# Two-layer encoder with gated delta-rule scan, rotary attention and spatial gating

A Trainium2 kernel in Tile, and a series of changes to it. Each change is traced through the code, then its result is given.

The kernel streams weight slabs through `raw`, splits them into `whi` and `wlo`, and multiplies them with split activations (those in `hT_h` and `hT_l` for the groups of `wi0`) into four `acc` banks per group. Between the parts of a projection, `sub()` advances generators in the lanes `front`, `back` and `side`; a positive yield spends credit, and a negative yield waits a number of units. In `back`, `batch()` solves 32×32 triangular blocks in `M` and `W`, `merge()` forms the off-diagonal blocks, and `scan()` runs the two-direction recurrence from `u_d`. Tiles share slots by tag, with eight in `big`; the keys in `done` order the tracing, and the framework derives semaphores from reads and writes of each tile, DRAM tiles included.

## The inputs

The reference program's inputs, by name, type and shape:

~~~text
x: float32 [1, 512, 2048]
norm0_g: float32 [1, 2048]
w_in0: float32 [1, 2048, 6688]
conv0_w: float32 [1, 5, 3072]
a_log0: float32 [1, 2, 8]
dt_bias0: float32 [1, 2, 8]
a_onorm_g0: float32 [1, 128]
b_qnorm_g0: float32 [1, 128]
b_knorm_g0: float32 [1, 128]
w_out0: float32 [1, 2048, 2048]
norm1_g: float32 [1, 2048]
w_in1: float32 [1, 2048, 6144]
c_ln_g1: float32 [1, 2048]
c_ln_b1: float32 [1, 2048]
c_ws1: float32 [1, 16, 128, 128]
c_bs1: float32 [1, 16, 128]
w_out1: float32 [1, 2048, 2048]
~~~

## The kernel

This version passes the check below. Parts that the changes do not touch are left out, as marked.

~~~python
from contextlib import ExitStack
import concourse.bass as bass
import concourse.tile as tile
from concourse import mybir
from concourse.masks import make_identity
from concourse._compat import with_exitstack
F32 = mybir.dt.float32
F32R = mybir.dt.float32r
AF = mybir.ActivationFunctionType
ALU = mybir.AluOpType
AX = mybir.AxisListType
P = 128
D = 2048
T = 512
NT = T // P
KT = D // P
H = 8
C = 64
NC = T // C
EPS = 1e-6
RSQ = 128.0 ** -0.5
@with_exitstack
def encoder(ctx: ExitStack, tc: tile.TileContext, x, norm0_g, w_in0, conv0_w, a_log0, dt_bias0,
# ... lines 24 to 29 left out
    sb = ctx.enter_context(tc.tile_pool(name="sb", bufs=1))
    ps = ctx.enter_context(tc.tile_pool(name="ps", bufs=1, space=bass.MemoryType.PSUM))
    dr = ctx.enter_context(tc.tile_pool(name="dr", bufs=1, space=bass.MemoryType.DRAM))
    n_ = [0]
    def uid(s):
        n_[0] += 1
        return f"{s}_{n_[0]}"
    def big(s, shape, dt=F32):
        return sb.tile(shape, dt, tag="big", bufs=8, name=uid(s))
    def m4(s, shape, dt=F32):
        return sb.tile(shape, dt, tag="m4", bufs=6, name=uid(s))
    def st(s, shape, dt=F32):
        return sb.tile(shape, dt, tag="st", bufs=12, name=uid(s))
    def tiny(s, shape):
        return sb.tile(shape, F32, tag="tiny", bufs=8, name=uid(s))
    def acc(s="acc"):
        return ps.tile([P, 512], F32, tag="acc", bufs=4, name=uid(s))
    def aux(s="aux"):
        return ps.tile([P, 512], F32, tag="aux", bufs=2, name=uid(s))
    def chain(s="chain"):
        return ps.tile([P, 512], F32, tag="chain", bufs=2, name=uid(s))
    def cst(s, shape, dt=F32):
        return sb.tile(shape, dt, tag=s, bufs=1, name=s)
    mm = nc.tensor.matmul
    ident = cst("ident", [P, P])
    make_identity(nc, ident)
    nhalf = cst("nhalf", [P, 16])
    nc.gpsimd.memset(nhalf, -0.5)
    ones = cst("ones", [P, P])
    nc.gpsimd.memset(ones, 1.0)
    def rsqrt(o, i):
        nc.gpsimd.tensor_tensor(o, i, nhalf[: i.shape[0], : i.shape[1]], op=ALU.pow)
    def transpose(o, i, k=P):
        nc.tensor.transpose(out=o, in_=i, identity=ident[:k, :k])
    al_d = dr.tile([3, 16, T], F32, name="al_d")
    kv_d = dr.tile([T, 2, 1024], F32, name="kv_d")
    g1_d = dr.tile([2, H, 4, C, C], F32, name="g1_d")
    g2_d = dr.tile([2, H, 4, C, C], F32, name="g2_d")
    u_d = dr.tile([P, 2, C * C], F32, name="u_d")
    e_d = dr.tile([3, P, 1024], F32, name="e_d")
    o_d = dr.tile([2, T, 1024], F32, name="o_d")
    ag_d = dr.tile([T, 1024], F32, name="ag_d")
    bg_d = dr.tile([H, P, T], F32, name="bg_d")
    bq_d = dr.tile([T, 1024], F32, name="bq_d")
    bk_d = dr.tile([T, 256], F32, name="bk_d")
    yb_d = dr.tile([H, P, T], F32, name="yb_d")
    x1_d = dr.tile([T, D], F32, name="x1_d")
    class Lane:
        def __init__(self, width):
            self.todo, self.credit, self.width = [], 0.0, width
        def add(self, gen, par=False, first=False):
            self.todo.insert(0 if first else len(self.todo), [gen, 0, par])
        def active(self):
            n = 1
            while n < min(self.width, len(self.todo)) and self.todo[n][2] and self.todo[n - 1][2]:
                n += 1
            return self.todo[:n]
        def busy(self):
            return any(z[1] <= 1 for z in self.active())
        def run(self, budget, w=1.0):
            for z in self.active():
                z[1] -= w
            self.credit = min(self.credit + budget, 1.0)
            while self.credit > 0:
                z = next((z for z in self.active() if z[1] < 0.35), None)
                if z is None:
                    self.credit = min(self.credit, 0.0)
                    return
                try:
                    c = next(z[0])
                except StopIteration:
                    self.todo.remove(z)
                    continue
                if c < 0:
                    z[1] = -c
                else:
                    self.credit -= c
        def drain(self):
            while self.todo:
                self.run(1.0)
    RATE = 0.42
    RATES = {'V0': 0.44, 'K1': 0.36, 'BG0': 0.44, 'BQ0': 0.46, 'A1': 0.4, 'Q1': 0.38, 'K0': 0.38}
    ST = [1, 4, 6, 9, 11, 14]
    front, back, side = Lane(2), Lane(4), Lane(1)
    done, pend = set(), []
    def spill(dst, src, wait=4, eng=None):
        pend.append([wait, dst, src, eng or nc.sync])
    def stored(key, wait=4):
        pend.append([wait, None, key, None])
    def tick(w=1.0):
        for z in pend:
            z[0] -= w
        while pend and pend[0][0] < 0.35:
            _, dst, src, eng = pend.pop(0)
            if dst is None:
                done.add(src)
            else:
                eng.dma_start(dst, src)
    def sub(w, dve):
        dve *= w
        tick(w)
        if front.busy() and back.busy():
            f = 0.75 if ("scan", 1) in done else 0.35 if len(front.todo) <= 4 else 0.45 if "W" in done else 0.55
            front.run(f * dve, w)
            back.run((1.0 - f) * dve, w)
        else:
            front.run(dve, w)
            back.run(dve, w)
        side.run(1.0, w)
    groups = []
    def group(name, w, c0, n, tr=False):
        groups.append((name, w, c0, n, tr))
    group("A2", wi0, 3776, 352)
    for nm, c0 in (("K0", 1024), ("K1", 1536), ("Q0", 0), ("Q1", 512)):
        group(nm, wi0, c0, 512, True)
    cols_of = {"V0": (2048, 512, True), "V1": (2560, 512, True), "A0": (3072, 352, False), "A1": (3424, 352, False),
               "BQ0": (4128, 512, False), "BQ1": (4640, 512, False), "BKV": (5152, 512, False)}
    ORD = "V0 BQ0 V1 BQ1 BKV A0 A1".split()
    for nm in ORD:
        group(nm, wi0, *cols_of[nm])
    for nm, c0 in (("BG0", 5664), ("BG1", 6176)):
        group(nm, wi0, c0, 512, True)
    for j in range(4):
        group(f"O{j}", wo0, j * 512, 512)
# ... lines 154 to 158 left out
    for j in range(4):
        group(f"R{j}", wo1, j * 512, 512)
    slabs = [(gi, q) for gi in range(len(groups)) for q in range(KT // 2)]
    raws, splits = {}, {}
    LOOK = 2
    def load_raw(qi):
        if qi >= len(slabs) or qi in raws:
            return
        gi, q = slabs[qi]
        _, w, c0, n, _ = groups[gi]
        raw = sb.tile([P, 2, 512], F32, tag="raw", bufs=3, name=uid("raw"))
        nc.sync.dma_start(raw[:, :, :n], w[q * 256:(q + 1) * 256, c0:c0 + n].rearrange("(a p) c -> p a c", p=P))
        raws[qi] = raw
    def split(i):
        if i >= 2 * len(slabs) or i in splits:
            return
        qi, a = divmod(i, 2)
        n = groups[slabs[qi][0]][3]
        raw = raws[qi]
        hi = sb.tile([P, 512], F32R, tag="whi", bufs=LOOK + 1, name=uid("whi"))
        lo = sb.tile([P, 512], F32R, tag="wlo", bufs=LOOK + 1, name=uid("wlo"))
        nc.scalar.copy(hi[:, :n], raw[:, a, :n])
        nc.vector.tensor_sub(lo[:, :n], raw[:, a, :n], hi[:, :n].bitcast(F32))
        splits[i] = (hi, lo)
        if a == 0:
            load_raw(qi + 2)
    pos = [0]
    wrm = cst("wrm", [P, 1])
    def warm(func):
        nc.scalar.activation(wrm, nhalf[:, 0:1], func)
    def proj(name, act, evac, first=None, late=None, func=None, tail=None):
        i0 = pos[0]
        nm, _, _, n, tr = groups[i0 // KT]
        assert nm == name, (nm, name)
        banks = [acc() for _ in range(4)]
        half = chain() if tail is not None else None
        rate = RATES.get(name, RATE) if i0 < 14 * KT else 0.45
        def part(i, b):
# ... lines 197 to 206 left out
        def part_(i, b, bank, cs):
# ... lines 208 to 216 left out
            else:
                mm(pt, lhsT=ah[:, s], rhs=hi[:, cs], start=f, stop=False)
                mm(pt, lhsT=ah[:, s], rhs=lo[:, cs], start=False, stop=False)
                mm(pt, lhsT=al[:, s], rhs=hi[:, cs], start=False, stop=l)
        tl = LOOK + 1 if tail is not None else 0
        for i in range(i0, i0 + KT - tl):
            for z in range(LOOK + 1 if i else 1):
                split(i + z)
            if late is not None and i == i0 + 10:
                late()
            if func is not None and i == i0 + 12:
                warm(func)
            for b in range(4):
                if first is not None and (b == 2 or i == 0 and b == 1):
                    next(first, None)
                part(i, b)
                sub(n / 512, rate)
            splits.pop(i)
        if tl:
            ks = range(i0 + KT - tl, i0 + KT)
            for i in ks:
                split(i)
            for b in range(4):
                for i in ks:
                    part(i, b)
        pos[0] = i0 + KT
    hT_h = [big("hTh", [P, 8, T], F32R) for _ in range(2)]
    hT_l = [big("hTl", [P, 8, T], F32R) for _ in range(2)]
    xts = [big("xt", [P, 2, D]) for _ in range(2)]
    rows = st("rows", [P, P])
    cvr = st("cvr", [P, P])
    def load_x(c0, n):
        for i in range(2):
            nc.sync.dma_start(xts[i][:, :, c0:c0 + n],
                              x2[i * 256:(i + 1) * 256, c0:c0 + n].rearrange("(t p) c -> p t c", p=P))
    for qi in range(2):
        raws[qi] = sb.tile([P, 2, 512], F32, tag="raw", bufs=3, name=uid("raw"))
    def load_half(k):
        _, w, c0, n, _ = groups[0]
        nc.scalar.dma_start(raws[k // 2][:, k % 2, :n], w[k * P:(k + 1) * P, c0:c0 + n])
    nc.scalar.dma_start(rows[0:16], norm0_g[0].rearrange("(k p) -> k p", p=P))
    for k in range(4):
        load_x(k * P, P)
# ... lines 260 to 265 left out
    load_x(1536, 512)
    nc.gpsimd.dma_start(rows[16:32], norm1_g[0].rearrange("(k p) -> k p", p=P))
    nc.gpsimd.dma_start(rows[32:48], c_bs1[0])
    nc.gpsimd.dma_start(rows[48:49], a_onorm_g0[0:1, :])
    nc.gpsimd.dma_start(cvr[0:120], conv0_w[0].rearrange("j (b p) -> (j b) p", p=P))
    cols = cst("cols", [P, 33])
    taps = cst("taps", [P, 120])
    gcol = cst("gcol", [P, 16])
    ssx = cst("ssx", [P, NT, 4])
    rs0 = cst("rs0", [P, NT])
    rs0B = cst("rs0B", [P, T])
    def x_turn(k):
        pt = chain("xk") if k % 2 else aux("xk")
        for t in range(NT):
            transpose(pt[:, t * P:(t + 1) * P], xts[t // 2][:, t % 2, k * P:(k + 1) * P])
        g = gcol[:, k:k + 1]
        hi = hT_h[k // 8][:, k % 8, :]
        nc.scalar.activation(hi, pt, AF.Copy, scale=g)
        nc.vector.scalar_tensor_tensor(hT_l[k // 8][:, k % 8, :], pt, g, hi.bitcast(F32), ALU.mult, ALU.subtract)
    def x_sq(q, t):
        jk = m4("jk", [P, 512])
        nc.scalar.activation(jk, xts[t // 2][:, t % 2, q * 512:(q + 1) * 512], AF.Square, accum_out=ssx[:, t, q:q + 1])
    def busy_pe(n):
        pt = aux("idle")
        for _ in range(n):
            mm(pt[:, 0:P], lhsT=ones, rhs=ones, start=True, stop=True)
    AHEAD = 2
    busy_pe(5)
    pc = chain("pc")
    transpose(pc[:, 0:16], rows[0:16, :], 16)
    nc.vector.tensor_copy(gcol, pc[:, 0:16])
    busy_pe(2)
    split(0)
    x_turn(0)
    busy_pe(4)
    def start():
        x_turn(1)
        split(1)
        yield
        x_sq(0, 0)
        for k in range(1, KT):
            if k + AHEAD - 1 < KT:
                x_turn(k + AHEAD - 1)
            x_sq(k // 4, k % 4)
            if k < KT - 1:
                yield
        nc.vector.tensor_reduce(rs0, ssx, AX.X, ALU.add)
        nc.vector.tensor_scalar(rs0, rs0, 1.0 / D, EPS, ALU.mult, ALU.add)
        rsqrt(rs0, rs0)
        yield
        pcol = aux()
        transpose(pcol[:, 0:49], rows[0:49, :], 49)
        transpose(pcol[:, 128:248], cvr[0:120, :], 120)
        nc.vector.tensor_copy(cols, pcol[:, 16:49])
        nc.vector.tensor_copy(taps, pcol[:, 128:248])
        yield
    def norm_row():
        dg = st("dg0", [P, NT, P])
        for t in range(NT):
            nc.vector.tensor_scalar(dg[:, t, :], ident, rs0[:, t:t + 1], None, ALU.mult)
        yield -3
        pt = aux()
        for t in range(NT):
            mm(pt[:, t * P:(t + 1) * P], lhsT=ones, rhs=dg[:, t, :], start=True, stop=True)
        nc.scalar.copy(rs0B, pt)
        yield 0.5
    def act_in(hs, ls):
        def f(k):
            return hs[k // 8][:, k % 8, :], ls[k // 8][:, k % 8, :]
        return f
    act0 = act_in(hT_h, hT_l)
    al_ps = []
    def evac_ag(c0, n):
        def f(t, pt):
            na = min(n, 1024 - c0)
            s = st("ag", [P, 352])
            nc.scalar.activation(s[:, :na], pt[:, :na], AF.Silu, scale=rs0[:, t:t + 1])
            spill(ag_d[t * P:(t + 1) * P, c0:c0 + na], s[:, :na])
            if n > na:
                if not al_ps:
                    al_ps.append(st("al", [P, NT, 64]))
                    nc.gpsimd.memset(al_ps[0], 0.0)
                nc.vector.tensor_scalar(al_ps[0][:, t, :].rearrange("p (g z) -> p g z", g=2)[:, :, 0:16],
# ... lines 349 to 353 left out
    sstat = cst("sstat", [P, H, NT])
    def conv_silu(kind, blk, s, dst):
        v = st("cv", [P, T])
        tp = lambda j: taps[:, j * 24 + blk:j * 24 + blk + 1]
        nc.scalar.activation(v, s, AF.Copy, scale=tp(2))
        yield -1
# ... lines 360 to 364 left out
        yield -2
        if kind == "v":
            nc.scalar.activation(dst, v, AF.Silu)
        else:
            nc.scalar.activation(dst, v.rearrange("p (c e i) -> p c e i", e=2, i=C), AF.Silu)
    def sumsq(src, h, z):
        nc.scalar.activation(z.rearrange("p (c e i) -> p c e i", e=2, i=C), src, AF.Square)
        yield -3
        pt = aux("ssq")
        for t in range(NT):
            transpose(pt[:, t * P:(t + 1) * P], z[:, t * P:(t + 1) * P])
        nc.vector.tensor_reduce(sstat[:, h, :], pt.rearrange("p (t d) -> p t d", t=NT), AX.X, ALU.add)
        yield 0.6
    def spill_nat(src4, j, h):
        yield -3
        pt = aux()
        for t in range(NT):
            transpose(pt[:, t * P:(t + 1) * P], src4(t))
        s = st("nat", [P, NT, P])
        nc.scalar.copy(s, pt.rearrange("p (t d) -> p t d", t=NT))
        yield -5
        nc.sync.dma_start(kv_d[:, j, h * P:(h + 1) * P].rearrange("(t p) d -> p t d", p=P), s)
    def force(key):
        n = 0
        while key not in done:
            n += 1
            assert n < 3000, key
            tick()
            front.run(1.0)
            back.run(1.0)
            side.run(1.0)
    def until(*keys):
        while not all(k in done for k in keys):
            yield -1
    def conv_gen(kind, g, b, s):
        h = g * 4 + b
        yield from conv_gen_(kind, g, b, s)
        done.add((kind, h))
    def conv_gen_(kind, g, b, s):
        h = g * 4 + b
        if kind == "v":
# ... lines 406 to 413 left out
        else:
            flat = kqT[g][:, b].rearrange("p c i -> p (c i)")
            yield from spill_nat(lambda t: flat[:, t * 256 + 64:t * 256 + 192], 0, h)
    def evac_conv(kind, g):
        def f(b, pt):
            s = st("cs", [P, T])
            nc.vector.tensor_mul(s, pt, rs0B)
            front.add(conv_gen(kind, g, b, s), True)
        return f
    def evac_bg(g):
        def f(b, pt):
            s = st("bg", [P, T])
            nc.vector.tensor_mul(s, pt, rs0B)
            spill(bg_d[g * 4 + b], s)
        return f
    def kq_chunk(h, c):
        return kqT[h // 4][:, h % 4, 2 * c:2 * c + 2, :].rearrange("p a i -> p (a i)")
# ... lines 431 to 435 left out
    def batch():
# ... lines 437 to 508 left out
        B = 32
# ... lines 510 to 512 left out
        for z, (r0, k0) in enumerate(blks):
# ... lines 514 to 517 left out
            if z < 2:
                nc.gpsimd.affine_select(out=dq, in_=dq, pattern=[[1, B], [-1, B]], compare_op=ALU.is_ge,
                                        fill=-1e30, base=0, channel_multiplier=0)
            dqs.append((dq, row, col))
            yield 1.15
        yield -6
# ... lines 524 to 526 left out
        M = big("M", [P, 4, B, B])
# ... lines 528 to 539 left out
        nc.vector.tensor_mul(c3, rk, egl)
        f, b = slice(0, 64), slice(64, 128)
        nc.vector.tensor_mul(rowM[f], beta[f], rk[f])
        nc.vector.tensor_copy(rowM[b], rk[b])
# ... lines 544 to 551 left out
        W = big("W", [P, 4, B, B])
        nc.gpsimd.memset(W[:, 0:2], 0.0)
        nc.gpsimd.affine_select(out=W[:, 0:2], in_=W[:, 0:2], pattern=[[0, 2], [1, B], [-1, B]],
                                compare_op=ALU.not_equal, fill=1.0, base=0, channel_multiplier=0)
        nc.scalar.copy(M[64:128, 3].rearrange("p j i -> p i j"), M[64:128, 2])
        spill(e_d[0, 0:64], M[0:64, 2].rearrange("p a b -> p (a b)"))
        spill(e_d[0, 64:128], M[64:128, 3].rearrange("p a b -> p (a b)"))
        prs = st("pr", [P, 2, 256])
        for j in range(B - 1):
# ... lines 561 to 566 left out
            yield 0.2 + m * n / 340.0
        f, b = slice(0, 64), slice(64, 128)
        brow = lambda q, z: beta[q, z * B:z * B + B].unsqueeze(2).to_broadcast([64, B, B])
        nc.vector.tensor_tensor(W[b, 1], W[b, 1], brow(b, 1), op=ALU.mult)
        nc.vector.tensor_tensor(W[f, 0], W[f, 0], beta[f, 0:B].unsqueeze(1).to_broadcast([64, B, B]), op=ALU.mult)
        flat = lambda z, r: W[r, z].rearrange("p a b -> p (a b)")
        nc.gpsimd.dma_start(e_d[1, b], flat(0, b))
        done.add("W")
        yield 1.2
        yield -2
        nc.scalar.copy(W[f, 3].rearrange("p j i -> p i j"), W[f, 1])
        nc.scalar.copy(W[b, 3].rearrange("p j i -> p i j"), W[b, 1])
        yield -2
        um = u_d[:, 0, :].rearrange("p (j i) -> p j i", i=C)
        h0, h1 = slice(0, B), slice(B, C)
        nc.gpsimd.dma_start(e_d[1, f], flat(3, f))
        nc.gpsimd.dma_start(e_d[2, f], flat(0, f))
        nc.gpsimd.dma_start(e_d[2, b], flat(3, b))
        fl = lambda t, z, q: t[:, z].rearrange("p a b -> p (a b)")[:, q * 512:q * 512 + 512]
        back.add(merge(0, (fl(M, 2, 0), fl(M, 2, 1), fl(M, 3, 0)), um[f, 0:B, B:C]), True, True)
        back.add(merge(1, (fl(W, 0, 0), fl(W, 0, 1), fl(W, 3, 0)), um[b, B:C, 0:B]), True, True)
        back.add(chunk_a(dqs, blks), True)
        nc.scalar.copy(W[f, 2].rearrange("p j i -> p i j"), W[f, 0])
        nc.vector.tensor_tensor(M[f, 1], W[f, 3], brow(f, 1), op=ALU.mult)
        nc.vector.tensor_tensor(M[b, 0], W[b, 0], brow(b, 0), op=ALU.mult)
        dd = st("dd", [P, 4, 2, C])
        tabs = ((c1, c1S, 1), (eg, c2S, 0), (c3, c3S, 0), (rk, rkS, 0))
        for i, (src, _, _) in enumerate(tabs):
            nc.vector.tensor_copy(dd[:, i], src.unsqueeze(1).to_broadcast([P, 2, C]))
        done.add("dd")
        yield 2.0
        yield -2
        pt = aux()
        for i in range(4):
            transpose(pt[:, i * P:(i + 1) * P], dd[:, i].rearrange("p a b -> p (a b)"))
        cT = st("cT", [P, 4, P])
        nc.scalar.copy(cT, pt.rearrange("p (i a) -> p i a", i=4))
        yield -3
        for dst, src in ((um[f, h0, h0], W[f, 2]), (um[f, h1, h1], M[f, 1]), (um[b, h0, h0], M[b, 0]),
                         (um[b, h1, h1], W[b, 1])):
            nc.gpsimd.dma_start(dst, src)
        for i, (_, dst, sw) in enumerate(tabs):
            cv = cT[:, i].rearrange("p (d e h c) -> p d e c h", d=2, e=2, h=H)
            for hf in range(2):
                e = hf ^ sw
                r = slice(hf * 64, hf * 64 + 64)
                nc.vector.tensor_copy(dst[r, e::2, :], cv[r, 0, e])
                nc.vector.tensor_copy(dst[r, 1 - e::2, :][:, ::-1, :], cv[r, 1, e])
            yield 0.4
        done.add("tabs")
    def chunk_a(dqs, blks):
        B = 32
        f, b = slice(0, 64), slice(64, 128)
        yield from until("G2")
        ua = u_d[:, 1, :].rearrange("p (j i) -> p j i", i=C)
        at = [((slice(k0, k0 + B), slice(r0, r0 + B)), (slice(r0, r0 + B), slice(k0, k0 + B))) for r0, k0 in blks]
        gqs = {}
        def gq_load(z):
            gqs[z] = m4("gq", [P, B, B])
            for d in range(2):
                nc.gpsimd.dma_start(gqs[z][d * 64:d * 64 + 64], g2_d[:, :, :, at[z][d][0], at[z][d][1]].rearrange(
                    "e h c j i -> (e h c) j i"))
        gq_load(0)
        yield from until("dd")
        gq_load(1)
        yield -10
        for z in range(3):
            gq, dq = gqs[z], dqs[z][0]
            nc.vector.tensor_tensor(gq[f], gq[f], dq[f].rearrange("p a b -> p b a"), op=ALU.mult)
            yield 1.15
            nc.vector.tensor_tensor(gq[b], gq[b], dq[b], op=ALU.mult)
            yield 1.15
            if z == 0:
                gq_load(2)
            for d, q in enumerate((f, b)):
                spill(ua[q, at[z][d][0], at[z][d][1]], gq[q])
            if z == 0:
                yield -3
        stored("A2")
        yield from until("A2", "tabs")
        back.add(scan())
        back.add(attention())
        side.add(queries())
    def merge(d, eb, dst):
        yield -4
        for w in (1, 0, 2):
            src = e_d[w, d * 64:d * 64 + 64, :].rearrange("q x -> (q x)").rearrange("(g p i) -> p g i", p=P, i=32)
            nc.gpsimd.dma_start(eb[w].rearrange("p (g i) -> p g i", i=32), src)
            yield -2
        yield -14
        src = eb[1]
        for w in range(2):
            pt = chain("mg")
            for g in range(16):
                gs = slice(g * 32, g * 32 + 32)
                for m in range(4):
                    r = slice(m * 32, m * 32 + 32)
                    mm(pt[r, gs], lhsT=eb[2 * w][r, gs], rhs=src[r, gs], start=True, stop=True)
                if g % 4 == 3:
                    yield -1
            z = eb[w]
            nc.scalar.activation(z, pt, AF.Copy, scale=(-1.0 if w else 1.0))
            src = z
            yield -2
        yield -2
        dv = dst.rearrange("(g m) j i -> m j g i", m=4)
        for m in range(4):
            nc.gpsimd.dma_start(dv[m], src[m * 32:m * 32 + 32].rearrange("p (g i) -> p g i", i=32))
        done.add(("T", d))
    def gram(dst, kind):
        for h in range(H):
            yield from until(("k", h), (kind, h))
            kv = kqT[h // 4][:, h % 4].rearrange("p (c e) i -> p c e i", e=4)
            pt = aux("gm")
            for c in range(4):
                for e in range(2):
                    kk = kv[:, c, 1 + e, :]
                    mm(pt[e * C:(e + 1) * C, c * C:(c + 1) * C], lhsT=kk, rhs=kk if kind == "k" else kv[:, c, 3 * e, :],
                       start=True, stop=True)
            s = st("G", [P, 4, C])
            nc.scalar.copy(s, pt[:, 0:256].rearrange("p (c z) -> p c z", c=4))
            for e in range(2):
                spill(dst[e, h].rearrange("c j i -> j c i"), s[e * C:(e + 1) * C])
            yield 0.6
        stored(("g", kind))
        yield from until(("g", kind))
    def gram_q():
        yield from gram(g2_d, "q")
        nc.vector.tensor_scalar(eps_o, sstat, EPS, P * EPS, ALU.add, ALU.mult)
        done.add("G2")
    def scan():
        S = m4("S", [P, 4, 2, P])
        VD = m4("VD", [P, 4, 2, P])
        nc.gpsimd.memset(VD, 0.0)
        TA = [m4("TA", [P, 2, 4, P]) for _ in range(2)]
        for z in TA:
            nc.gpsimd.memset(z, 0.0)
        uv = u_d.rearrange("(d e h c) w (j i) -> d e c w j h i", d=2, e=2, h=H, i=C)
        steps = [(g, s) for g in range(2) for s in range(NC)]
        slab = {}
        def halves(s):
            pf = s % 2
            return s, NC - 1 - s, slice(pf * 64, pf * 64 + 64), slice(64 - pf * 64, 128 - pf * 64)
        def load(it):
            if it >= len(steps):
                return
            g, s = steps[it]
            cf, cb, rf, rb = halves(s)
            ta = TA[it % 2]
            kv = m4("kv", [P, 2, 512])
            for d, c, r in ((0, cf, rf), (1, cb, rb)):
                for w in range(2):
                    nc.sync.dma_start(ta[r, w, :, r], uv[d, c % 2, c // 2, w][:, g * 4:g * 4 + 4, :])
                nc.sync.dma_start(kv[r], kv_d[c * C:(c + 1) * C, :, g * 512:(g + 1) * 512])
            slab[it] = (ta, kv, st("ob", [P, 4, P]))
        def s1(it, b):
            g, s = steps[it]
            cf, cb, rf, rb = halves(s)
            ta, kv, ob = slab[it]
            h = g * 4 + b
            hs = slice(b * P, (b + 1) * P)
            pt = chain("sc")
            wk = st("wk", [P, 3, P])
            R = wk[:, 0, :]
            if s == 0:
                nc.vector.tensor_scalar(R, kv[:, 1, hs], -1.0, None, ALU.mult)
            else:
                mm(pt[:, 0:128], lhsT=kq_chunk(h, cf), rhs=S[:, b, 0, :], start=True, stop=True)
                mm(pt[:, 128:256], lhsT=kq_chunk(h, cb), rhs=S[:, b, 1, :], start=True, stop=True)
                nc.vector.scalar_tensor_tensor(R[rf], pt[rb, 0:128], c1S[rb, s, h:h + 1], kv[rf, 1, hs],
                                               ALU.mult, ALU.subtract)
                nc.vector.scalar_tensor_tensor(R[rb], pt[rf, 128:256], c1S[rf, s, h:h + 1], kv[rb, 1, hs],
                                               ALU.mult, ALU.subtract)
            return pt, wk
        def s2(it, b, pt, wk):
            g, s = steps[it]
            cf, cb, rf, rb = halves(s)
            ta, kv, ob = slab[it]
            h = g * 4 + b
            mm(pt[:, 256:384], lhsT=ta[:, 0, b, :], rhs=wk[:, 0, :], start=True, stop=True)
            nc.scalar.activation(wk[:, 1, :], pt[:, 256:384], AF.Copy, scale=rkS[:, s, h:h + 1])
            if s < NC - 1:
                vd = VD[:, (s % 2) * 2 + b % 2]
                nc.scalar.activation(vd[rf, 0, :], pt[rf, 256:384], AF.Copy, scale=c3S[rf, s, h:h + 1])
                nc.scalar.activation(vd[rb, 1, :], pt[rb, 256:384], AF.Copy, scale=c3S[rb, s, h:h + 1])
        def s3(it, b, pt, wk):
            g, s = steps[it]
            cf, cb, rf, rb = halves(s)
            ta, kv, ob = slab[it]
            h = g * 4 + b
            hs = slice(b * P, (b + 1) * P)
            vn, oi = wk[:, 1, :], wk[:, 2, :]
            mm(pt[:, 384:512], lhsT=ta[:, 1, b, :], rhs=vn, start=True, stop=True)
            if s < NC - 1:
                vd = VD[:, (s % 2) * 2 + b % 2]
                su = aux("su")
                mm(su[:, 0:256], lhsT=kv[:, 0, hs], rhs=vd.rearrange("p a b -> p (a b)"), start=True, stop=True)
            if s == 0:
                nc.scalar.activation(ob[:, b, :], pt[:, 384:512], AF.Copy, scale=-1.0)
            else:
                nc.scalar.copy(oi, pt[:, 384:512])
            if s < NC - 1:
                if s == 0:
                    nc.scalar.activation(S[:, b], su[:, 0:256].rearrange("p (a b) -> p a b", a=2), AF.Copy, scale=-1.0)
                else:
                    for d, c in ((0, cf), (1, cb)):
                        pi = d * 64 + (c % 2) * 32 + h * 4 + c // 2
                        nc.vector.scalar_tensor_tensor(S[:, b, d, :], S[:, b, d, :], glB[:, pi:pi + 1],
                                                       su[:, d * P:(d + 1) * P], ALU.mult, ALU.subtract)
            if s > 0:
                nc.vector.scalar_tensor_tensor(ob[rf, b, :], pt[rf, 0:128], c2S[rf, s, h:h + 1], oi[rf],
                                               ALU.mult, ALU.subtract)
                nc.vector.scalar_tensor_tensor(ob[rb, b, :], pt[rb, 128:256], c2S[rb, s, h:h + 1], oi[rb],
                                               ALU.mult, ALU.subtract)
            if b == 3:
                for d, c, r in ((0, cf, rf), (1, cb, rb)):
                    spill(o_d[d, c * C:(c + 1) * C, g * 512:(g + 1) * 512],
                                        ob[r].rearrange("p a b -> p (a b)"))
                slab.pop(it)
                load(it + 2)
        yield from until(("T", 0), ("T", 1), "A2", *[("v", h) for h in range(4)])
        load(0)
        load(1)
        yield -12
        prev = None
        for it in range(len(steps)):
            if it == NC:
                s3(*prev)
                prev = None
            if it == NC - 3:
                yield from until(*[("v", h) for h in range(4, H)])
            for b in range(4):
                z = s1(it, b)
                yield -1
                if prev is not None:
                    s3(*prev)
                yield -1 if steps[it][1] == 0 else -2
                s2(it, b, *z)
                if steps[it][1] < NC - 1:
                    yield -1
                prev = (it, b, *z)
        s3(*prev)
        stored(("scan", 1))
        yield from until(("scan", 1))
        front.add(ya_out(0), True)
        front.add(ya_out(1), True)
    kTV = [None]
    att = [None]
    gqk = cst("gqk", [P, 2, P])
    nc.gpsimd.dma_start(gqk[:, 0, :], b_qnorm_g0[0:1, :].to_broadcast([P, P]))
    nc.gpsimd.dma_start(gqk[:, 1, :], b_knorm_g0[0:1, :].to_broadcast([P, P]))
    def evac_bq(g):
        def f(t, pt):
            z = st("bq", [P, 512])
            nc.scalar.activation(z, pt, AF.Copy, scale=rs0[:, t:t + 1])
            spill(bq_d[t * P:(t + 1) * P, g * 512:(g + 1) * 512], z)
        return f
    def evac_bkv(t, pt):
        if kTV[0] is None:
            kTV[0] = big("kTV", [P, 4, 1024], F32R)
            att[0] = big("att", [P, 8, NT, P])
        vh = kTV[0][:, 2, t * 256:(t + 1) * 256]
        nc.scalar.activation(vh, pt[:, 256:512], AF.Copy, scale=rs0[:, t:t + 1])
        z = st("bk", [P, 256])
        nc.scalar.activation(z, pt[:, 0:256], AF.Copy, scale=rs0[:, t:t + 1])
        spill(bk_d[t * P:(t + 1) * P, :], z)
        nc.vector.scalar_tensor_tensor(kTV[0][:, 3, t * 256:(t + 1) * 256], pt[:, 256:512], rs0[:, t:t + 1],
                                       vh.bitcast(F32), ALU.mult, ALU.subtract)
    def tables():
        for w in range(2):
            nc.sync.dma_start(att[0][:, 2 * w], cos_t.rearrange("(t p) d -> p t d", p=P))
            nc.sync.dma_start(att[0][:, 2 * w + 1], sin_t.rearrange("(t p) d -> p t d", p=P))
        yield -6
        yield from until("BKV")
        for w in (1, 0):
# ... lines 842 to 845 left out
            z = att[0][:, 2 * w + 1].rearrange("p t (a b f) -> p t a b f", a=2, b=2)
            gs = g.rearrange("p (a b f) -> p a b f", a=2, b=2)
            for b in range(2):
                for a in range(2):
                    zz = z[:, :, a, b, :]
                    nc.gpsimd.tensor_tensor(zz, zz, gs[:, a, 1 - b, :].unsqueeze(1).to_broadcast([P, NT, 32]),
                                            op=ALU.mult)
            yield -2
    heads = [(1, bk_d[:, n * P:(n + 1) * P]) for n in range(2)] + [(0, bq_d[:, h * P:(h + 1) * P]) for h in range(H)]
    def load_head(i):
        if i < len(heads):
            nc.sync.dma_start(att[0][:, 4 + i % 2], heads[i][1].rearrange("(t p) d -> p t d", p=P))
    def rope(i):
        w, _ = heads[i]
        tb = att[0]
        v = tb[:, 4 + i % 2]
        t1, t2 = tb[:, 6], tb[:, 7]
        if i + 1 < len(heads):
            yield from until("BQ0" if i < 5 else "BQ1")
            load_head(i + 1)
# ... lines 866 to 887 left out
    def head_turn(v, hi, lo):
        pq = aux("pq")
        for t in range(NT):
            transpose(pq[:, t * P:(t + 1) * P], v[:, t, :])
        nc.scalar.copy(hi, pq)
        nc.vector.tensor_sub(lo, pq, hi.bitcast(F32))
    def keys():
        yield from tables()
        for n in range(2):
            if n == 0:
                load_head(0)
                yield -6
            v = yield from rope(n)
            head_turn(v, kTV[0][:, 0, n * T:(n + 1) * T], kTV[0][:, 1, n * T:(n + 1) * T])
            yield 0.6
        done.add("keys")
    qqs = {}
    def queries():
        yield from until("keys")
        for h in range(H):
            v = yield from rope(2 + h)
            yield from until(("score", h - 2) if h >= 2 else ("scan", 1))
            qq = m4("qq", [P, 2, T], F32R)
            head_turn(v, qq[:, 0, :], qq[:, 1, :])
            qqs[h] = qq
            done.add(("qq", h))
            yield -1
    def attention():
        N = H * NT
# ... lines 917 to 931 left out
        def least(i):
            mx = tiny("mx", [P, 4])
            nc.vector.tensor_reduce(mx[:, 1:2], items[i], AX.X, ALU.min)
            items[i] = (items[i], mx)
        def expo(i):
            sc, mx = items[i]
            p = st("p", [P, T])
            nc.scalar.activation(p, sc, AF.Exp, bias=mx[:, 1:2], scale=-1.0, accum_out=mx[:, 2:3])
            items[i] = (p, mx)
            if i == N - 1:
                done.add("expo")
        def normal(i):
            p, mx = items[i]
            nc.vector.reciprocal(mx[:, 3:4], mx[:, 2:3])
            if i % 2:
                nc.scalar.activation(p, p, AF.Copy, scale=mx[:, 3:4])
            else:
                nc.vector.tensor_scalar(p, p, mx[:, 3:4], None, ALU.mult)
# ... lines 950 to 961 left out
        def rest(i):
            nc.vector.tensor_sub(*items.pop(i))
# ... lines 964 to 979 left out
        B = 4
# ... lines 981 to 1001 left out
        def load():
            nonlocal ready
            while ready < H and ("yb", ready) in done:
                nc.sync.dma_start(yo[:, ready, :], yb_d[ready])
                nc.sync.dma_start(sg[:, ready, :], bg_d[ready])
                ready += 1
# ... lines 1008 to 1031 left out
        def load(t):
            if t < NT:
                ld[t] = [st(z, [P, 4, P]) for z in ("of", "ob2", "ag2")]
                for z, src in zip(ld[t], (o_d[0], o_d[1], ag_d)):
                    nc.sync.dma_start(z, src[t * P:(t + 1) * P, gs].rearrange("p (h d) -> p h d", h=4))
# ... lines 1037 to 1095 left out
    def act_y(k):
        if k < 8:
            force(("ya", k // 4))
            return yaT[k // 4][:, 0, k % 4, :], yaT[k // 4][:, 1, k % 4, :]
        force(("ybT", k - 8))
        return ybT[0][:, k - 8, :], ybT[1][:, k - 8, :]
# ... lines 1102 to 1104 left out
        def load():
            for t in range(NT):
                xr.append(st("xr", [P, 512]))
                nc.sync.dma_start(xr[t], x2[t * P:(t + 1) * P, js])
        def evac(t, pt):
            z = xr[t]
            nc.vector.tensor_add(z, pt, z)
            spill(x1_d[t * P:(t + 1) * P, js], z)
            jk = st("jk", [P, 512])
            nc.scalar.activation(jk, z, AF.Square, accum_out=ss1[:, t, j:j + 1])
# ... lines 1115 to 1139 left out
    bst = sb.tile([P, 120], F32, tag="taps", bufs=1, name="bst")[:, 0:96].rearrange("p (t j s) -> p t j s", t=NT, j=4)
    vt = []
    def evac_v1(j):
        def f(t, pt):
            if not vt:
                vt.extend(big("vt", [P, 2, D]) for _ in range(2))
            z = vt[t // 2][:, t % 2, j * 512:(j + 1) * 512]
            nc.scalar.activation(z, pt, AF.Gelu, scale=rs1[:, t:t + 1])
            front.add(stats(z, t, j))
        return f
    def stats(z, t, j):
        nc.vector.bn_stats(bst[:, t, j, :], z)
        yield 0.6
# ... lines 1153 to 1175 left out
    def gate_evac(sgs):
        def f(t, pt):
            if t % 2 == 0:
                sgs.append(m4("sg1", [P, 2, 512]))
            nc.scalar.activation(sgs[t // 2][:, t % 2, :], pt, AF.Silu, scale=rs1[:, t:t + 1])
        return f
    def u_evac(us):
        def f(t, pt):
            if t % 2 == 0:
                us.append(m4("u1", [P, 2, 512]))
            nc.scalar.activation(us[t // 2][:, t % 2, :], pt, AF.Gelu, scale=rs1[:, t:t + 1])
        return f
# ... lines 1188 to 1204 left out
        def v_split(a):
            g = j * 4 + a
            cs = slice(g * P, (g + 1) * P)
            vh = st("vh", [P, NT, P], F32R)
            vl = st("vl", [P, NT, P], F32R)
            for i in range(2):
                nc.scalar.copy(vh[:, 2 * i:2 * i + 2, :], vt[i][:, :, cs])
                nc.vector.tensor_sub(vl[:, 2 * i:2 * i + 2, :], vt[i][:, :, cs],
                                     vh[:, 2 * i:2 * i + 2, :].bitcast(F32))
            vhl[a] = (vh.rearrange("p n c -> p (n c)"), vl.rearrange("p n c -> p (n c)"))
        def z_out(a):
            g = j * 4 + a
            if g % 8 == 0:
                zT[g // 8] = big("zT", [P, 8, T])
            pz = aux("pz")
            for t in range(NT):
                transpose(pz[:, t * P:(t + 1) * P], us[t // 2][:, t % 2, a * P:(a + 1) * P])
            nc.scalar.copy(zT[g // 8][:, g % 8, :], pz)
# ... lines 1223 to 1258 left out
    def z_splits():
        for k in range(2, KT):
            yield from until(("z", k // 4))
            z_split(k)
            yield 0.6
# ... lines 1264 to 1269 left out
    def actz(k):
        force(("zs", k))
        return zs[k]
# ... lines 1273 to 1277 left out
        def evac(t, pt):
            nc.vector.tensor_add(xr[t], pt, xr[t])
            if j < 3:
                spill(out2[t * P:(t + 1) * P, js], xr[t])
            else:
                nc.sync.dma_start(out2[t * P:(t + 1) * P, js], xr[t])
        def tail(t, pt, c):
            z = xr[t][:, c:c + 256]
            nc.vector.tensor_add(z, pt, z)
            eng = nc.scalar if c else nc.sync
            eng.dma_start(out2[t * P:(t + 1) * P, j * 512 + c:j * 512 + c + 256], z)
# ... lines 1289 to 1291 left out
_INS = ["x", "norm0_g", "w_in0", "conv0_w", "a_log0", "dt_bias0", "a_onorm_g0", "b_qnorm_g0", "b_knorm_g0",
        "w_out0", "norm1_g", "w_in1", "c_ln_g1", "c_ln_b1", "c_ws1", "c_bs1", "w_out1"]
_OUTS = [((1, 512, 2048), "float32")]
def _rope_tables():
    import numpy as np
    t = np.arange(T)
    nf = P // 4
    inv = np.float32(10000.0) ** (-np.arange(nf, dtype=np.float32) / np.float32(nf))
    row = (t // 64).astype(np.float32)[:, None] * inv
    col = (t % 64).astype(np.float32)[:, None] * inv
    cos = np.concatenate([np.cos(row), np.cos(row), np.cos(col), np.cos(col)], axis=-1)
    sin = np.concatenate([-np.sin(row), np.sin(row), -np.sin(col), np.sin(col)], axis=-1)
    return np.ascontiguousarray(cos, dtype=np.float32), np.ascontiguousarray(sin, dtype=np.float32)
def kernel(**inputs):
# ... lines 1306 to 1313 left out
    for name, a in [(n, inputs[n]) for n in _INS] + [("cos_t", cos), ("sin_t", sin)]:
        a = _np.ascontiguousarray(a)
        arrays[f"in_{name}_dram"] = a
        args.append(nc.dram_tensor(f"in_{name}_dram", a.shape, _mybir.dt.from_np(a.dtype), kind="ExternalInput").ap())
    for i, (shape, dtype) in enumerate(_OUTS):
        dt = _mybir.dt.from_np(_np.dtype(dtype))
        args.append(nc.dram_tensor(f"out_{i}_dram", shape, dt, kind="ExternalOutput").ap())
# ... lines 1321 to 1327 left out
~~~

## The check

Each version is built for the chip and then run in the instruction-level simulator with its race detector on. The run must end, and the outputs must be finite and agree with the reference within bounds. A version can fail by a data race (a PSUM bank conflict among them), a semaphore race, a deadlock, NaN or inf, wrong values, a read of memory that it has not written, or a refusal by the build. The simulator fills memory that was never written with NaN and refuses most reads of bytes that still belong to an earlier tile. Tile gives a tile its slot at its first write; tiles of one tag take their slots in the order in which the code first writes them, while other ready work may be reordered; a deadlock over slots is found when the kernel is built.

## Change 1, to the kernel above

~~~diff
--- before.py
+++ after.py
@@ -595,6 +595,10 @@
             nc.vector.tensor_copy(dd[:, i], src.unsqueeze(1).to_broadcast([P, 2, C]))
         done.add("dd")
         yield 2.0
+        yield -8
+        for dst, src in ((um[f, h0, h0], W[f, 2]), (um[f, h1, h1], M[f, 1]), (um[b, h0, h0], M[b, 0]),
+                         (um[b, h1, h1], W[b, 1])):
+            nc.gpsimd.dma_start(dst, src)
         yield -2
         pt = aux()
         for i in range(4):
~~~

The change issues the four diagonal-block DMAs into `um` after a `yield -8` that follows `done.add("dd")`, and keeps the later set of the same DMAs. Two things are to be checked: whether `W[f, 2]`, `M[f, 1]`, `M[b, 0]` and `W[b, 1]` hold their final values at both issues, and whether both sets of writes to `u_d` land before `scan()` loads them into `TA`.

`W[f, 2]`, `M[f, 1]`, `M[b, 0]` and `W[b, 1]` are all written before `done.add("dd")`. Afterwards `merge(0)` loads into and overwrites `fl(M, 2, 0)`, `fl(M, 2, 1)` and `fl(M, 3, 0)`, which lie in planes 2 and 3 of `M`. `merge(1)` uses planes 0 and 3 of `W`. The diagonal DMAs read planes 0 and 1 of `M` and planes 1 and 2 of `W`. No source plane is a merge plane, so both issues carry the same final values.

The second set stands before `done.add("tabs")` in `batch()`. `chunk_a()` runs `yield from until("A2", "tabs")` before `back.add(scan())`, so the loads from `uv` are traced behind both sets. All of them address the tile `u_d`. The framework tracks write-after-write and read-after-write there: the second set follows the first, and each load into `TA` that reads those blocks waits for both. The blocks that `merge()` writes are other bytes, and `scan()` also waits for `("T", 0)` and `("T", 1)`.

Verdict: it passes the check.

Result: the version passed the check.

## Change 2, to the kernel above

~~~diff
--- before.py
+++ after.py
@@ -77,8 +77,8 @@
     class Lane:
         def __init__(self, width):
             self.todo, self.credit, self.width = [], 0.0, width
-        def add(self, gen, par=False, first=False):
-            self.todo.insert(0 if first else len(self.todo), [gen, 0, par])
+        def add(self, gen, par=False):
+            self.todo.append([gen, 0, par])
         def active(self):
             n = 1
             while n < min(self.width, len(self.todo)) and self.todo[n][2] and self.todo[n - 1][2]:
@@ -582,9 +582,9 @@
         nc.gpsimd.dma_start(e_d[1, f], flat(3, f))
         nc.gpsimd.dma_start(e_d[2, f], flat(0, f))
         nc.gpsimd.dma_start(e_d[2, b], flat(3, b))
-        fl = lambda t, z, q: t[:, z].rearrange("p a b -> p (a b)")[:, q * 512:q * 512 + 512]
-        back.add(merge(0, (fl(M, 2, 0), fl(M, 2, 1), fl(M, 3, 0)), um[f, 0:B, B:C]), True, True)
-        back.add(merge(1, (fl(W, 0, 0), fl(W, 0, 1), fl(W, 3, 0)), um[b, B:C, 0:B]), True, True)
+        eb = big("eb", [P, 8, 512])
+        back.add(merge(0, eb, um[f, 0:B, B:C]), True)
+        back.add(merge(1, eb, um[b, B:C, 0:B]), True)
         back.add(chunk_a(dqs, blks), True)
         nc.scalar.copy(W[f, 2].rearrange("p j i -> p i j"), W[f, 0])
         nc.vector.tensor_tensor(M[f, 1], W[f, 3], brow(f, 1), op=ALU.mult)
@@ -596,15 +596,16 @@
         done.add("dd")
         yield 2.0
         yield -2
+        for dst, src in ((um[f, h0, h0], W[f, 2]), (um[f, h1, h1], M[f, 1]), (um[b, h0, h0], M[b, 0]),
+                         (um[b, h1, h1], W[b, 1])):
+            nc.gpsimd.dma_start(dst, src)
+        yield -2
         pt = aux()
         for i in range(4):
             transpose(pt[:, i * P:(i + 1) * P], dd[:, i].rearrange("p a b -> p (a b)"))
         cT = st("cT", [P, 4, P])
         nc.scalar.copy(cT, pt.rearrange("p (i a) -> p i a", i=4))
-        yield -3
-        for dst, src in ((um[f, h0, h0], W[f, 2]), (um[f, h1, h1], M[f, 1]), (um[b, h0, h0], M[b, 0]),
-                         (um[b, h1, h1], W[b, 1])):
-            nc.gpsimd.dma_start(dst, src)
+        yield -2
         for i, (_, dst, sw) in enumerate(tabs):
             cv = cT[:, i].rearrange("p (d e h c) -> p d e c h", d=2, e=2, h=H)
             for hf in range(2):
@@ -648,23 +649,23 @@
         back.add(attention())
         side.add(queries())
     def merge(d, eb, dst):
-        yield -4
+        yield -6
         for w in (1, 0, 2):
             src = e_d[w, d * 64:d * 64 + 64, :].rearrange("q x -> (q x)").rearrange("(g p i) -> p g i", p=P, i=32)
-            nc.gpsimd.dma_start(eb[w].rearrange("p (g i) -> p g i", i=32), src)
+            nc.gpsimd.dma_start(eb[:, d * 3 + w, :].rearrange("p (g i) -> p g i", i=32), src)
             yield -2
-        yield -14
-        src = eb[1]
+        yield -11
+        src = eb[:, d * 3 + 1, :]
         for w in range(2):
             pt = chain("mg")
             for g in range(16):
                 gs = slice(g * 32, g * 32 + 32)
                 for m in range(4):
                     r = slice(m * 32, m * 32 + 32)
-                    mm(pt[r, gs], lhsT=eb[2 * w][r, gs], rhs=src[r, gs], start=True, stop=True)
+                    mm(pt[r, gs], lhsT=eb[r, d * 3 + 2 * w, gs], rhs=src[r, gs], start=True, stop=True)
                 if g % 4 == 3:
                     yield -1
-            z = eb[w]
+            z = eb[:, 6 + w, :] if d == 0 else eb[:, 3 + w, :]
             nc.scalar.activation(z, pt, AF.Copy, scale=(-1.0 if w else 1.0))
             src = z
             yield -2
@@ -787,7 +788,7 @@
         yield from until(("T", 0), ("T", 1), "A2", *[("v", h) for h in range(4)])
         load(0)
         load(1)
-        yield -12
+        yield -15
         prev = None
         for it in range(len(steps)):
             if it == NC:
@@ -800,10 +801,9 @@
                 yield -1
                 if prev is not None:
                     s3(*prev)
-                yield -1 if steps[it][1] == 0 else -2
+                yield -2
                 s2(it, b, *z)
-                if steps[it][1] < NC - 1:
-                    yield -1
+                yield -1
                 prev = (it, b, *z)
         s3(*prev)
         stored(("scan", 1))
~~~

The change gives `merge()` a new `big` tile `eb`, appends the merges to `back`, issues the diagonal `um` DMAs earlier and alters several yields. Two things are to be checked: whether `eb` gets one of the eight `big` slots without waiting on work that itself waits for `eb`, and whether both merges, in their new lane position, set `("T", d)` before anything needed to reach them depends on it.

`batch()` now traces the four diagonal DMAs, the last readers of `M` and `W`, after `yield 2.0` and one `yield -2`. `merge()` opens with `yield -6` and is appended behind `batch()` in `todo`. `Lane.run()` lowers each active wait by the same `w` and resumes the first entry below 0.35. `batch()` has the shorter wait and the earlier place, so its DMAs precede both merges' loads into `eb`. Their sources were written before `done.add("dd")` and need nothing from `eb`. `M` and `W` thus give up their slots first; `eb` takes one and returns it after the `dv[m]` DMAs.

`merge()` contains no `until`, only fixed negative yields, and ends with `done.add(("T", d))`. `scan()` is appended by `chunk_a()`, which stands behind both merges, and it is added without `par`. `active()` admits an entry past index 0 only when it and its predecessor are `par`. `scan()` therefore starts at index 0, after both merges have left `todo`, with both keys set.

Verdict: it passes the check.

Result: the version passed the check.

## Change 3, on top of change 1

~~~diff
--- before.py
+++ after.py
@@ -582,9 +582,9 @@
         nc.gpsimd.dma_start(e_d[1, f], flat(3, f))
         nc.gpsimd.dma_start(e_d[2, f], flat(0, f))
         nc.gpsimd.dma_start(e_d[2, b], flat(3, b))
-        fl = lambda t, z, q: t[:, z].rearrange("p a b -> p (a b)")[:, q * 512:q * 512 + 512]
-        back.add(merge(0, (fl(M, 2, 0), fl(M, 2, 1), fl(M, 3, 0)), um[f, 0:B, B:C]), True, True)
-        back.add(merge(1, (fl(W, 0, 0), fl(W, 0, 1), fl(W, 3, 0)), um[b, B:C, 0:B]), True, True)
+        eb = big("eb", [P, 8, 512])
+        back.add(merge(0, eb, um[f, 0:B, B:C]), True, True)
+        back.add(merge(1, eb, um[b, B:C, 0:B]), True, True)
         back.add(chunk_a(dqs, blks), True)
         nc.scalar.copy(W[f, 2].rearrange("p j i -> p i j"), W[f, 0])
         nc.vector.tensor_tensor(M[f, 1], W[f, 3], brow(f, 1), op=ALU.mult)
@@ -655,20 +655,20 @@
         yield -4
         for w in (1, 0, 2):
             src = e_d[w, d * 64:d * 64 + 64, :].rearrange("q x -> (q x)").rearrange("(g p i) -> p g i", p=P, i=32)
-            nc.gpsimd.dma_start(eb[w].rearrange("p (g i) -> p g i", i=32), src)
+            nc.gpsimd.dma_start(eb[:, d * 3 + w, :].rearrange("p (g i) -> p g i", i=32), src)
             yield -2
         yield -14
-        src = eb[1]
+        src = eb[:, d * 3 + 1, :]
         for w in range(2):
             pt = chain("mg")
             for g in range(16):
                 gs = slice(g * 32, g * 32 + 32)
                 for m in range(4):
                     r = slice(m * 32, m * 32 + 32)
-                    mm(pt[r, gs], lhsT=eb[2 * w][r, gs], rhs=src[r, gs], start=True, stop=True)
+                    mm(pt[r, gs], lhsT=eb[r, d * 3 + 2 * w, gs], rhs=src[r, gs], start=True, stop=True)
                 if g % 4 == 3:
                     yield -1
-            z = eb[w]
+            z = eb[:, 6 + w, :] if d == 0 else eb[:, 3 + w, :]
             nc.scalar.activation(z, pt, AF.Copy, scale=(-1.0 if w else 1.0))
             src = z
             yield -2
~~~

The change moves the `merge()` operands from half planes of `M` and `W` to a new `big` tile `eb`, with both sets of diagonal `um` DMAs kept. Two things are to be checked: whether each `eb` plane is overwritten only after its last reader, and whether `M` or `W`, read until the later DMAs, can release a `big` slot without depending on the loads into `eb`.

`merge(0)` loads planes 0 to 2 of `eb` and writes planes 6 and 7. `merge(1)` loads planes 3 to 5; it writes plane 3 after the 64 matmuls that read planes 3 and 4, and plane 4 after those that read 5 and 3. Every overwrite follows its last reader.

`hT_h` and `hT_l` hold four of the eight `big` slots for `act0`. `kqT[0]` and `kqT[1]`, 4·16·64 fp32 each, need 16 KiB apiece; `big`, `m4`, `st`, `raw`, `whi` and `wlo` already take 200 KiB of the about 208 in the Trainium skill's SBUF page, so they share `big`. `M` and `W` hold the last two.

`back.add(..., True, True)` puts the merges first, so the load into `eb` is traced after `yield -4`, the diagonal sets after `yield -8` and later. All are `nc.gpsimd.dma_start`, and the skill's PSUM page calls that queue strict FIFO. The load waits for `M` or `W`; these wait for the diagonal DMAs; those stand behind the load. The projection matmuls that still read `hT_h` and `hT_l` stand behind those of `merge()` in TensorE's program order, and `scan()`, which reads `kqT`, needs `("T", d)`. No slot returns.

Verdict: it deadlocks.

Result: the version deadlocked.

~~~text
DeadlockException: Deadlock detected!
Tile eb_476_2916 (needed by I-2985, InstDMACopy from kernel.py::658) is waiting for a slot of tag 'big' of pool 'sb' (bufs=8); all of that tag's slots are held by M_322_1882, W_380_2259, hTh_1_88, hTh_2_89, hTl_3_90, hTl_4_91, kqT_102_609, kqT_103_610.
Tile whi_517_3187 (needed by I-3189, InstTensorCopy from kernel.py::180) is waiting for a slot of tag 'whi' of pool 'sb' (bufs=3); all of that tag's slots are held by whi_505_3067, whi_507_3104, whi_513_3133.
If the tiles on a line above must be live at the same time, raise bufs= for their tag or give some of them another tag.
  line 1325, in kernel: with _tile.TileContext(nc) as tc:
~~~

## Change 4, to the kernel above

~~~diff
--- before.py
+++ after.py
@@ -582,9 +582,9 @@
         nc.gpsimd.dma_start(e_d[1, f], flat(3, f))
         nc.gpsimd.dma_start(e_d[2, f], flat(0, f))
         nc.gpsimd.dma_start(e_d[2, b], flat(3, b))
-        fl = lambda t, z, q: t[:, z].rearrange("p a b -> p (a b)")[:, q * 512:q * 512 + 512]
-        back.add(merge(0, (fl(M, 2, 0), fl(M, 2, 1), fl(M, 3, 0)), um[f, 0:B, B:C]), True, True)
-        back.add(merge(1, (fl(W, 0, 0), fl(W, 0, 1), fl(W, 3, 0)), um[b, B:C, 0:B]), True, True)
+        eb = big("eb", [P, 8, 512])
+        back.add(merge(0, eb, um[f, 0:B, B:C]), True, True)
+        back.add(merge(1, eb, um[b, B:C, 0:B]), True, True)
         back.add(chunk_a(dqs, blks), True)
         nc.scalar.copy(W[f, 2].rearrange("p j i -> p i j"), W[f, 0])
         nc.vector.tensor_tensor(M[f, 1], W[f, 3], brow(f, 1), op=ALU.mult)
@@ -595,16 +595,17 @@
             nc.vector.tensor_copy(dd[:, i], src.unsqueeze(1).to_broadcast([P, 2, C]))
         done.add("dd")
         yield 2.0
+        yield -8
+        for dst, src in ((um[f, h0, h0], W[f, 2]), (um[f, h1, h1], M[f, 1]), (um[b, h0, h0], M[b, 0]),
+                         (um[b, h1, h1], W[b, 1])):
+            nc.gpsimd.dma_start(dst, src)
         yield -2
         pt = aux()
         for i in range(4):
             transpose(pt[:, i * P:(i + 1) * P], dd[:, i].rearrange("p a b -> p (a b)"))
         cT = st("cT", [P, 4, P])
         nc.scalar.copy(cT, pt.rearrange("p (i a) -> p i a", i=4))
-        yield -3
-        for dst, src in ((um[f, h0, h0], W[f, 2]), (um[f, h1, h1], M[f, 1]), (um[b, h0, h0], M[b, 0]),
-                         (um[b, h1, h1], W[b, 1])):
-            nc.gpsimd.dma_start(dst, src)
+        yield -2
         for i, (_, dst, sw) in enumerate(tabs):
             cv = cT[:, i].rearrange("p (d e h c) -> p d e c h", d=2, e=2, h=H)
             for hf in range(2):
@@ -651,20 +652,20 @@
         yield -4
         for w in (1, 0, 2):
             src = e_d[w, d * 64:d * 64 + 64, :].rearrange("q x -> (q x)").rearrange("(g p i) -> p g i", p=P, i=32)
-            nc.gpsimd.dma_start(eb[w].rearrange("p (g i) -> p g i", i=32), src)
+            nc.gpsimd.dma_start(eb[:, d * 3 + w, :].rearrange("p (g i) -> p g i", i=32), src)
             yield -2
         yield -14
-        src = eb[1]
+        src = eb[:, d * 3 + 1, :]
         for w in range(2):
             pt = chain("mg")
             for g in range(16):
                 gs = slice(g * 32, g * 32 + 32)
                 for m in range(4):
                     r = slice(m * 32, m * 32 + 32)
-                    mm(pt[r, gs], lhsT=eb[2 * w][r, gs], rhs=src[r, gs], start=True, stop=True)
+                    mm(pt[r, gs], lhsT=eb[r, d * 3 + 2 * w, gs], rhs=src[r, gs], start=True, stop=True)
                 if g % 4 == 3:
                     yield -1
-            z = eb[w]
+            z = eb[:, 6 + w, :] if d == 0 else eb[:, 3 + w, :]
             nc.scalar.activation(z, pt, AF.Copy, scale=(-1.0 if w else 1.0))
             src = z
             yield -2
~~~

The change gives `merge()` a new `big` tile `eb` and moves the diagonal `um` DMAs ahead of the `dd` transposes, behind a `yield -8`. Two things are to be checked: whether a `big` slot for `eb` comes free without waiting on anything that follows from `merge()`, and whether all blocks of `u_d` that `scan()` loads into `TA` are written before those loads.

Eight tiles can hold `big` at once. `hT_h` and `hT_l` take four, since `act0` feeds the projections up to `BG1`. `kqT[0]` and `kqT[1]`, 4096 fp32 each by their indexing, take two, because the other printed tags leave no 32 KiB free. `M` and `W` take the last two, and their last readers are the four diagonal DMAs.

`back.add(merge(0, eb, ...), True, True)` puts each merge at the head of `todo`. After `yield 2.0` the merges are resumed first and wait 4; `batch()` then waits 8. The first `nc.gpsimd.dma_start(eb[:, d * 3 + w, :]...` is traced ahead of `nc.gpsimd.dma_start(dst, src)`, on one FIFO queue whose waits are taken before dispatch. The load needs a slot from `M` or `W`, since the projections that would free `hT_h` and `hT_l` have matmuls behind those of `merge()` in TensorE's program order; that slot needs the diagonal DMAs to finish, and they cannot issue until the load does. The circle is closed.

At the second place the code order is right: the DMAs precede `done.add("tabs")`, and `chunk_a()` adds `scan()` after that key. The build stops earlier, at `eb`.

Verdict: it deadlocks.

Result: the version deadlocked.

~~~text
DeadlockException: Deadlock detected!
Tile eb_476_2916 (needed by I-2985, InstDMACopy from kernel.py::655) is waiting for a slot of tag 'big' of pool 'sb' (bufs=8); all of that tag's slots are held by M_322_1882, W_380_2259, hTh_1_88, hTh_2_89, hTl_3_90, hTl_4_91, kqT_102_609, kqT_103_610.
Tile whi_517_3183 (needed by I-3185, InstTensorCopy from kernel.py::180) is waiting for a slot of tag 'whi' of pool 'sb' (bufs=3); all of that tag's slots are held by whi_505_3067, whi_507_3100, whi_513_3129.
If the tiles on a line above must be live at the same time, raise bufs= for their tag or give some of them another tag.
  line 1322, in kernel: with _tile.TileContext(nc) as tc:
~~~

## Change 5, to the kernel above

~~~diff
--- before.py
+++ after.py
@@ -278,6 +278,10 @@
         pt = chain("xk") if k % 2 else aux("xk")
         for t in range(NT):
             transpose(pt[:, t * P:(t + 1) * P], xts[t // 2][:, t % 2, k * P:(k + 1) * P])
+        if k == 0:
+            pc = chain("pc")
+            transpose(pc[:, 0:16], rows[0:16, :], 16)
+            nc.vector.tensor_copy(gcol, pc[:, 0:16])
         g = gcol[:, k:k + 1]
         hi = hT_h[k // 8][:, k % 8, :]
         nc.scalar.activation(hi, pt, AF.Copy, scale=g)
@@ -285,23 +289,14 @@
     def x_sq(q, t):
         jk = m4("jk", [P, 512])
         nc.scalar.activation(jk, xts[t // 2][:, t % 2, q * 512:(q + 1) * 512], AF.Square, accum_out=ssx[:, t, q:q + 1])
-    def busy_pe(n):
-        pt = aux("idle")
-        for _ in range(n):
-            mm(pt[:, 0:P], lhsT=ones, rhs=ones, start=True, stop=True)
-    AHEAD = 2
-    busy_pe(5)
-    pc = chain("pc")
-    transpose(pc[:, 0:16], rows[0:16, :], 16)
-    nc.vector.tensor_copy(gcol, pc[:, 0:16])
-    busy_pe(2)
-    split(0)
-    x_turn(0)
-    busy_pe(4)
+    AHEAD = 3
+    for k in range(AHEAD):
+        if k:
+            split(k - 1)
+        x_turn(k)
+    for z in range(LOOK + 1):
+        split(z)
     def start():
-        x_turn(1)
-        split(1)
-        yield
         x_sq(0, 0)
         for k in range(1, KT):
             if k + AHEAD - 1 < KT:
~~~

The change removes `busy_pe()`, fills `gcol` inside `x_turn(0)`, sets `AHEAD` to 3 and traces three turns and three splits before `start()`. Two things are to be checked: whether `gcol` is written before each `x_turn()` scales by it, and whether the early splits and turns fit the slots of `raw`, `whi`, `wlo`, `chain` and `aux` without waiting on later work that needs them.

In `x_turn(0)` the transpose of `rows[0:16, :]` into `pc` and `nc.vector.tensor_copy(gcol, pc[:, 0:16])` stand before `g = gcol[:, k:k + 1]`. The activation and the `scalar_tensor_tensor` that use `g` follow, and every later turn is traced after them. The read-after-write on `gcol` orders each scale behind the copy.

`x_turn(0)` takes an `aux` bank and `chain("pc")`, `x_turn(1)` a `chain` bank, `x_turn(2)` an `aux` bank: two of each tag, against `bufs=2`. `x_turn(3)` in `start()` reuses the bank of `pc`, whose reader is already traced. Splits 0, 1 and 2 fill the `LOOK + 1` = 3 slots of `whi` and `wlo`. `split(3)` comes at `i` = 1, after the four `part(0, b)` calls that read split 0. `split(0)` calls `load_raw(2)`, the third of three `raw` tiles. `split(2)` calls `load_raw(3)`, which needs the slot of `raws[0]`; its readers, splits 0 and 1, are traced earlier. Each reuse thus waits only on earlier work.

Verdict: it passes the check.

Result: the version passed the check.

## Change 6, to the kernel above

~~~diff
--- before.py
+++ after.py
@@ -582,9 +582,9 @@
         nc.gpsimd.dma_start(e_d[1, f], flat(3, f))
         nc.gpsimd.dma_start(e_d[2, f], flat(0, f))
         nc.gpsimd.dma_start(e_d[2, b], flat(3, b))
-        fl = lambda t, z, q: t[:, z].rearrange("p a b -> p (a b)")[:, q * 512:q * 512 + 512]
-        back.add(merge(0, (fl(M, 2, 0), fl(M, 2, 1), fl(M, 3, 0)), um[f, 0:B, B:C]), True, True)
-        back.add(merge(1, (fl(W, 0, 0), fl(W, 0, 1), fl(W, 3, 0)), um[b, B:C, 0:B]), True, True)
+        eb = big("eb", [P, 8, 512])
+        back.add(merge(0, eb, um[f, 0:B, B:C]), True, True)
+        back.add(merge(1, eb, um[b, B:C, 0:B]), True, True)
         back.add(chunk_a(dqs, blks), True)
         nc.scalar.copy(W[f, 2].rearrange("p j i -> p i j"), W[f, 0])
         nc.vector.tensor_tensor(M[f, 1], W[f, 3], brow(f, 1), op=ALU.mult)
@@ -601,10 +601,7 @@
             transpose(pt[:, i * P:(i + 1) * P], dd[:, i].rearrange("p a b -> p (a b)"))
         cT = st("cT", [P, 4, P])
         nc.scalar.copy(cT, pt.rearrange("p (i a) -> p i a", i=4))
-        yield -3
-        for dst, src in ((um[f, h0, h0], W[f, 2]), (um[f, h1, h1], M[f, 1]), (um[b, h0, h0], M[b, 0]),
-                         (um[b, h1, h1], W[b, 1])):
-            nc.gpsimd.dma_start(dst, src)
+        yield -2
         for i, (_, dst, sw) in enumerate(tabs):
             cv = cT[:, i].rearrange("p (d e h c) -> p d e c h", d=2, e=2, h=H)
             for hf in range(2):
@@ -651,20 +648,20 @@
         yield -4
         for w in (1, 0, 2):
             src = e_d[w, d * 64:d * 64 + 64, :].rearrange("q x -> (q x)").rearrange("(g p i) -> p g i", p=P, i=32)
-            nc.gpsimd.dma_start(eb[w].rearrange("p (g i) -> p g i", i=32), src)
+            nc.gpsimd.dma_start(eb[:, d * 3 + w, :].rearrange("p (g i) -> p g i", i=32), src)
             yield -2
         yield -14
-        src = eb[1]
+        src = eb[:, d * 3 + 1, :]
         for w in range(2):
             pt = chain("mg")
             for g in range(16):
                 gs = slice(g * 32, g * 32 + 32)
                 for m in range(4):
                     r = slice(m * 32, m * 32 + 32)
-                    mm(pt[r, gs], lhsT=eb[2 * w][r, gs], rhs=src[r, gs], start=True, stop=True)
+                    mm(pt[r, gs], lhsT=eb[r, d * 3 + 2 * w, gs], rhs=src[r, gs], start=True, stop=True)
                 if g % 4 == 3:
                     yield -1
-            z = eb[w]
+            z = eb[:, 6 + w, :] if d == 0 else eb[:, 3 + w, :]
             nc.scalar.activation(z, pt, AF.Copy, scale=(-1.0 if w else 1.0))
             src = z
             yield -2
~~~

The change gives `merge()` a new `big` tile `eb`, removes the four DMAs from `W` and `M` into the diagonal blocks of `um`, and shortens the yield that stood before them. Two things are to be checked: whether `eb` gets a `big` slot without waiting on work that depends on `merge()`, and whether every block of `u_d` that `scan()` loads into `TA` has been written.

Without the four DMAs, the last accesses to `M` are the `spill()` of its planes 2 and 3 into `e_d[0]` and the work of `batch()` up to the products into `M[f, 1]` and `M[b, 0]`. `W` is last read by the copies, products and `e_d` DMAs that `batch()` traces before `done.add("dd")`. None of these touches `eb`, and the gpsimd ones are traced ahead of the loads that follow `yield -4` in `merge()`. Both slots come free on their own, so `eb` is served and `merge()` runs.

`um` is `u_d[:, 0, :]` seen as 64×64 matrices. `merge()` writes `um[f, 0:B, B:C]` and `um[b, B:C, 0:B]`, one 32×32 quadrant each. The removed DMAs carried `W[f, 2]`, `M[f, 1]`, `M[b, 0]` and `W[b, 1]` into the quadrants `h0, h0` and `h1, h1`; those values are still computed but stay in SBUF. `done.add("tabs")` is still reached, so `scan()` starts. Its `load()` copies whole matrices, four heads at a time, of `uv[d, c % 2, c // 2, w]` for `w` = 0 into `ta`, diagonal quadrants included. Memory never written is NaN in the simulator, and the load of `u_d` reads it.

Verdict: it produces NaN or inf.

Result: the version produced NaN or inf.

~~~text
NonfiniteError: u_d_78 has 8192 nan elements, 50%
~~~
